# A change to a kernel

A Trainium2 kernel in raw Bass. Each change is traced through the code before it is run; then its result is given, and at the end why.

## The inputs

From the reference program:

~~~python
D_MODEL = 1024
BATCH = 1
SEQ = 512
DEPTH = 2
HEAD_DIM = 64
RET_HEADS = 8
DIL_HEADS = 8
SB_HEADS = D_MODEL // HEAD_DIM
RET_WIDTH = RET_HEADS * HEAD_DIM
DIL_WIDTH = DIL_HEADS * HEAD_DIM
SB_WIDTH = SB_HEADS * HEAD_DIM
HYB_IN = 4 * RET_WIDTH + 3 * DIL_WIDTH
D_FF = 2816
BLOCK = 128
RET_CHUNK = 128
RET_ROPE_THETA = 10000.0
ROPE_THETA = 500000.0
ROPE_DIM = HEAD_DIM // 4
DILATED_PATTERNS = ((128, 1), (512, 4), (2048, 16))
NORM_EPS = 1e-6
GN_EPS = 1e-5
N_EVEN = (DEPTH + 1) // 2
N_ODD = DEPTH // 2
MIX_WIDTH = D_MODEL
POOL_WIDTH = D_MODEL // 2
POOL_WINDOWS = (2, 4, 8, 16)
POOL_GROUPS = len(POOL_WINDOWS)
POOL_GC = POOL_WIDTH // POOL_GROUPS
NSA_HEADS = (MIX_WIDTH - POOL_WIDTH) // HEAD_DIM
KV_GROUPS = 2
HEADS_PER_GROUP = NSA_HEADS // KV_GROUPS
N_BRANCH = 3
CMP_LEN = 32
CMP_STRIDE = 16
SEL_LEN = 64
SEL_TOPN = 16
WINDOW = 512
Q_BLOCK = 128
D_FF_2 = 4 * D_MODEL
ROPE_THETA_2 = 10000.0
EPS = 1e-6
NEG = -1e30
FORCED_SCORE = 1e4
def setup_inputs(seed=0):
    out = dict(first_inputs(seed))
    for name, value in second_inputs(seed + 1).items():
        if name != "x":
            out[name + "_2"] = value
    return out
def setup_inputs(seed=0):
    import zlib
    import numpy as np
    out = dict(_drawn_inputs(seed))
    spreads = {}
    factors = {'ffn1_norm': 3.903,
     'ffn2_norm': 5.185,
     'ret_gn': 6.666,
     'final_norm': 2.67,
     'b_mod_2': 2.736,
     'norm1_2': 6.794,
     'q_norm_2': 8.0,
     'k_norm_2': 8.0}
    for name, (base, spread) in spreads.items():
        noise = np.random.default_rng([zlib.crc32(name.encode()), seed]).standard_normal(out[name].shape)
        drawn = base * np.exp(spread * noise) if base else spread * noise
        out[name] = __import__('jax').numpy.asarray(drawn.astype(out[name].dtype))
    for name, factor in factors.items():
        out[name] = (out[name] * factor).astype(out[name].dtype)
    return out
~~~

## The kernel

This version passes the check below. Parts that the changes do not touch are left out, as marked.

~~~python
from contextlib import ExitStack
import numpy as np
import concourse.bass as bass
from concourse import mybir
ACT = mybir.ActivationFunctionType
ALU = mybir.AluOpType
F32 = mybir.dt.float32
F32R = mybir.dt.float32r
I32 = mybir.dt.int32
X = mybir.AxisListType.X
S = 512
D = 1024
KD = 8
NFF = 22
NFF2 = 32
CUT = 24
NEG = -1e30
UNIT = 2048
NUNIT = 70
NRAW = 3
NHL = 3
HALF = 4
AHEAD = 2
OPR = 0.25
LATE = 25
SMALL = 1024
P_FFN1N, P_MIXN, P_FFN2N, P_FINAL = 0, 16, 32, 48
P_N1, P_N2, P_BMOD, P_PSC, P_C, P_PE = 56, 72, 88, 184, 192, 200
P_COLS = 328
class Count:
    def __init__(self, sem):
        self.sem, self.value = sem, 0
class Queued:
    def __init__(self, engine, issue):
        self.engine, self.issue, self.count, self.step = engine, issue, None, 1
    def then_inc(self, count, step=1):
        self.count, self.step = count, step
        count.value += step
        self.engine.newest = (count.sem, count.value)
        return self.engine.newest
    def play(self, e):
        i = self.issue(e)
        if self.count is not None:
            i.then_inc(self.count.sem, self.step)
class Engine:
    def __init__(self):
        self.queue, self.newest = [], None
    def wait(self, *marks):
        for m in marks:
            if isinstance(m, list):
                self.wait(*m)
            elif m is not None:
                self.put(lambda e, m=m: e.wait_ge(*m))
# ... lines 54 to 56 left out
    def dma(self, count, dst, src):
        return self.put(lambda e: e.dma_start(dst, src)).then_inc(count, 16)
    def mm(self, out, lhsT, rhs, start=True, stop=True):
        return self.put(lambda e: e.matmul(out, lhsT, rhs, start=start, stop=stop))
    def three(self, out, ah, al, bh, bl, start=True, stop=True):
        self.mm(out, ah, bh, start=start, stop=False)
        self.mm(out, ah, bl, start=False, stop=False)
        return self.mm(out, al, bh, start=False, stop=stop)
# ... lines 65 to 70 left out
    def tt(self, out, a, b, op):
        return self.put(lambda e: e.tensor_tensor(out, a, b, op))
    def ts(self, out, a, s, op, s2=None, op2=None):
        if op2 is None:
            return self.put(lambda e: e.tensor_scalar(out, a, s, None, op))
        return self.put(lambda e: e.tensor_scalar(out, a, s, s2, op, op2))
    def stt(self, out, a, s, b, op, op2):
        return self.put(lambda e: e.scalar_tensor_tensor(out=out, in0=a, scalar=s, in1=b, op0=op, op1=op2))
# ... lines 79 to 88 left out
    def fill(self, out, v):
        return self.put(lambda e: e.memset(out, v))
# ... lines 91 to 93 left out
class Marks(dict):
    def __missing__(self, key):
        return None
def f(ap):
    return ap.bitcast(F32)
def tokens(j, n=128):
    return slice(128 * j, 128 * j + n)
def half_rows(par):
    return slice(64 * par, 64 * par + 64), slice(64 - 64 * par, 128 - 64 * par)
def run(gen, *others):
    debt, n = [0.0] * len(others), 0
    while True:
# ... lines 106 to 110 left out
        for i, (g, rate, start) in enumerate(others):
            if n > start:
                debt[i] += rate
            while debt[i] >= 1:
                debt[i] -= 1
                next(g, None)
def chain(*gens):
    for g in gens:
        yield from g
def drain(gen):
    for _ in gen:
        pass
def queue_all(nc, ctx, dram, upto):
    pe, act, dve, pool, sp = (Engine() for _ in range(5))
    def sem(name):
        return Count(ctx.enter_context(nc.semaphore(name)))
    s_dense, s_turn, s_score, s_weigh = sem("s_dense"), sem("s_turn"), sem("s_score"), sem("s_weigh")
    s_cmp, s_sums, s_spread = sem("s_cmp"), sem("s_sums"), sem("s_spread")
# ... lines 129 to 135 stand in the diff
    s_heads, s_dve = sem("s_heads"), sem("s_dve")
    s_sum = sem("s_sum")
    s_scaled, s_kept, s_window, s_fill = sem("s_scaled"), sem("s_kept"), sem("s_window"), sem("s_fill")
    s_raw = [sem(f"s_raw{i}") for i in range(NRAW)]
    s_mod = [sem(f"s_mod{i}") for i in range(2)]
    s_in = iter([sem(f"s_in{i}") for i in range(60)])
    s_out = [sem(f"s_out{i}") for i in range(KD)]
    base = (nc.sbuf_base + 31) // 32 * 32
    size = (nc.sbuf_usable_end - base) // 32 * 32 - 64
    ctx.enter_context(nc.sbuf_tensor("arena", [128, size // 4], F32))
    psum = [ctx.enter_context(nc.psum_tensor(f"bank{i}", [128, 512], F32)) for i in range(8)]
    used = 0
    def fix(name, shape, dt=F32):
        nonlocal used
# ... lines 150 to 156 left out
    res = [fix(f"x{m}", [128, 512]) for m in range(KD)]
    ident = fix("ident", [128, 128])
    onesr = fix("ones", [128, 128], F32R)
    ones = f(onesr[:, :])
    par = fix("par", [128, P_COLS])
# ... lines 162 to 166 left out
    h_var, h_rs, h_rt = (fix(n, [128, 32]) for n in ("var", "rs", "rt"))
    rt2 = fix("rt2", [128, 32])
    R = fix("R", [128, 512])
# ... lines 170 to 174 left out
    n_acc, n_sq = [fix("n_acc", [128, 512])], [[fix(f"n_sq{i}", [128, 512]) for i in range(2)]]
    rc, ms, n_tmp = (fix(n, [128, 4]) for n in ("n_rc", "n_ms", "n_tmp"))
    units = base + used
    n_acc.append(at(64, "n2_acc", [128, 512]))
    n_sq.append([at(65 + i, f"n2_sq{i}", [128, 512]) for i in range(2)])
    rc2, ms2, n_tmp2 = (at(67 + i, n, [128, 4]) for i, n in enumerate(("n2_rc", "n2_ms", "n2_tmp")))
# ... lines 181 to 186 left out
    def rsqrt(out, v, tmp, v_ready):
        root = rt2[0:v.shape[0], 0:v.shape[1]]
        dve.wait(v_ready)
        guess = dve.ts(out.bitcast(I32), v.bitcast(I32), -0.5, ALU.mult, float(0x5F3759DF), ALU.add).then_inc(s_dve)
        dve.wait(guess)
        better = dve.tt(root, out, v, ALU.mult).then_inc(s_dve)
        for i in range(3):
            dve.wait(better)
            step = dve.stt(tmp, root, -0.5, out, ALU.mult, ALU.mult).then_inc(s_dve)
            dve.wait(step)
            if i < 2:
                dve.stt(root, tmp, 1.5, root, ALU.add, ALU.mult)
            better = dve.stt(out, tmp, 1.5, out, ALU.add, ALU.mult).then_inc(s_dve)
        return better
    w_blocks, w_pos, w_last = dram["w"].shape[0], 0, None
    w_came, w_high, w_low, w_done = Marks(), Marks(), Marks(), Marks()
    def fetch(i):
        if i < w_blocks:
            sp.wait(w_low[i - NRAW])
            w_came[i] = sp.dma(s_raw[i % NRAW], w_raw[i % NRAW][:, :], dram["w"][i])
    def split(i):
        if i < w_blocks:
            raw, hi, lo = w_raw[i % NRAW], w_hi[i % NHL], w_lo[i % NHL]
            act.wait(w_came[i], w_done[i - NHL])
            w_high[i] = act.copy_as(hi[:, :], raw[:, :]).then_inc(s_high)
            dve.wait(w_high[i])
            w_low[i] = dve.tt(lo[:, :], raw[:, :], f(hi[:, :]), ALU.subtract).then_inc(s_low)
            fetch(i + NRAW)
    def take(n, splits=True):
        nonlocal w_pos
# ... lines 217 to 227 left out
    def tile_product(out, wh, wl, A, A_ready, k, start, stop, tok=None):
# ... lines 229 to 239 left out
        w_last = pe.mm(out, *low_product, start=False, stop=stop).then_inc(s_dense)
        return w_last
    def gemm_t(b, A, A_ready, ks, free):
        pe.wait(free)
        for i, k in enumerate(ks):
            wh, wl = take(1)
            tile_product(psum[b][:, :], wh, wl, A, A_ready, k, i == 0, i == len(ks) - 1)
            yield
        return w_last
# ... lines 249 to 271 left out
    def gemm_n(A, A_ready, free, each, first=False):
# ... lines 273 to 276 left out
    def tr(b, j, src, n=128):
        rows = src.shape[-1]
        return pe.turn(psum[b][0:rows, n * j:n * j + n], src, ident[0:n, 0:n])
    def parcol(col):
        return par[:, col:col + 1]
    def end():
        return [e.newest for e in (pe, act, dve, pool)]
    def prep(A, A_ready, m, gcol, x_ready, free):
        x, g = res[m][:, :], parcol(gcol + m)
        act.wait(x_ready, free)
        high = act.copy_as(A[m][0][:, :], x, scale=g).then_inc(s_high)
        dve.wait(high)
        low = dve.stt(A[m][1][:, :], x, g, f(A[m][0][:, :]), ALU.mult, ALU.subtract).then_inc(s_low)
        A_ready[m, "high"], A_ready[m] = high, low
        add_square(0, m, x, x_ready)
    R_ready = R_used = spread_done = None
    def diagonals(rc, rc_ready):
        dve.wait(rc_ready, spread_done)
# ... lines 295 to 329 stand in the diff
    def ffn1(place, A, A_ready, after_x, before, banks, mods_done):
        nonlocal R_used
        H, H_ready = place_h[place], Marks()
        tg = [at(60 + i, f"tg{i}_{w_pos}", [128, 512]) for i in range(2)]
        tu = [at(62 + i, f"tu{i}_{w_pos}", [128, 512]) for i in range(2)]
# ... lines 335 to 355 stand in the diff
            if j > 17:
                act.wait(mods_done)
            high[j] = act.copy_as(H[j][0][:, :], u[:, :]).then_inc(s_high)
# ... lines 359 to 364 stand in the diff
            down = yield from gemm_t(4 + m % 2, H, H_ready, range(NFF), added[m - 2])
            added[m] = residual(m, 4 + m % 2, 0.5, down)
            after_x(m, added[m], up)
        return [up_free[NFF - 1], added[7]]
    def modulate(todo, before, done):
        tag = f"{todo[0][0]}{todo[0][1]}"
        raw = [at(52 + 2 * i, f"mod_raw{i}_{tag}", [128, 1024]) for i in range(2)]
        total = at(56, "mod_acc" + tag, [128, 1024])
        h, l = (at(58 + i, f"mod_{'hl'[i]}_{tag}", [128, 512], F32R) for i in range(2))
        junk = at(69, "mod_junk" + tag, [128, 128])
        parts = [(lay, s, k) for lay, s in todo for k in range(KD)]
        came, mac = Marks(), Marks()
        def load(i):
            if i < len(parts):
                lay, s, k = parts[i]
                src = dram["w_mod"][lay, 128 * k:128 * k + 128, 1024 * s:1024 * s + 1024]
                sp.wait(mac[i - 2], before)
                came[i] = sp.dma(s_mod[i % 2], raw[i % 2][:, :], src)
# ... lines 383 to 386 left out
        for lay, s in todo:
            for k in range(KD):
                r, ck = raw[i % 2], cact[:, k:k + 1]
                dve.wait(came[i])
                if k == 0:
                    dve.wait(cact_ready, low)
                    mac[i] = dve.ts(total[:, :], r[:, :], ck, ALU.mult).then_inc(s_mac)
                else:
                    dve.wait(mac[i - 1])
                    mac[i] = dve.stt(total[:, :], r[:, :], ck, total[:, :], ALU.mult, ALU.add).then_inc(s_mac)
# ... lines 397 to 399 left out
            for q in range(2):
# ... lines 401 to 404 left out
                low = dve.tt(l[:, :], part, f(h[:, :]), ALU.subtract).then_inc(s_low)
# ... lines 406 to 409 left out
                product = pe.mm(psum[7][:, :], onesr[:, :], l[:, :], start=False).then_inc(s_spread)
                yield
                for e in range(4):
                    col = 48 * lay + 8 * s + 4 * q + e
                    dve.wait(product, column)
                    column = dve.ttr(junk[:, :], psum[7][:, tokens(e)], ident[:, :], 1.0, 0.0, ALU.mult,
                                     ALU.add, mod[:, col:col + 1]).then_inc(s_column)
# ... lines 417 to 419 left out
            ready = dve.tt(m, m, par[:, P_BMOD + cols:P_BMOD + cols + 8], ALU.add).then_inc(s_rot)
            if s in (1, 4):
# ... lines 422 to 424 left out
                plus = dve.ts(g, m, 1.0, ALU.add).then_inc(s_dve)
                dve.wait(plus)
                ready = dve.tt(g, g, par[:, n:n + 8], ALU.mult).then_inc(s_rot)
# ... lines 428 to 430 left out
    def stack(src, src_ready, j, b, free, q, k2, before):
        bank = psum[b]
        n = 64 * q.shape[1]
        pe.wait(src_ready, free)
        for p in range(n // 128):
            turned = tr(b, p, src[:, tokens(p)]).then_inc(s_turn)
# ... lines 437 to 440 left out
        for par in range(2):
            own, other = half_rows(par)
            high = act.copy_as(q[own, par::2, tok], bt[own]).then_inc(s_high)
            if k2 is not None:
                high = act.copy_as(k2[other, par::2, tok], bt[own]).then_inc(s_high)
        yield
        dve.wait(high, before)
        for par in range(2):
            own, other = half_rows(par)
            low = dve.tt(q[other, par::2, tok], bt[own], f(q[own, par::2, tok]), ALU.subtract).then_inc(s_low)
            if k2 is not None:
                low = dve.tt(k2[own, par::2, tok], bt[own], f(q[own, par::2, tok]), ALU.subtract).then_inc(s_low)
        yield
        return turned, low
    def stacks(tok, tok_ready, free, q, k2, turned, stacked, before, ahead=None):
# ... lines 456 to 461 left out
    def rotate(s, C, Sn, tmp, *ready):
# ... lines 463 to 472 left out
        return dve.tt(s, s, m.rearrange("p (h w) -> p h w", h=nh), ALU.add).then_inc(s_dve)
    def values(j, product, vh, vl, cols, rc, before):
        src = psum[j][:, cols]
        act.wait(product, before)
        if rc is None:
            high = act.copy_as(vh[:, j, :], src).then_inc(s_high)
            dve.wait(high)
            return dve.tt(vl[:, j, :], src, f(vh[:, j, :]), ALU.subtract).then_inc(s_low)
        r = rc[:, j:j + 1]
        high = act.copy_as(vh[:, j, :], src, scale=r).then_inc(s_high)
        dve.wait(high)
        return dve.stt(vl[:, j, :], src, r, f(vh[:, j, :]), ALU.mult, ALU.subtract).then_inc(s_low)
    def head_out(B, B_ready, k, h, b, product, before):
        src = psum[b][0:64, :]
        rows, _ = half_rows(h % 2)
        act.wait(product, before)
        high = act.copy_as(B[k][0][rows, :], src).then_inc(s_high)
        dve.wait(high, before)
        low = dve.tt(B[k][1][rows, :], src, f(B[k][0][rows, :]), ALU.subtract).then_inc(s_low)
# ... lines 492 to 501 left out
    def softmax(items, table, P, PT, banks, before):
        n = len(items)
        score, masked, prob, scaled, turned, high, low, weighed = (Marks() for _ in range(8))
        masked[-2], masked[-1], low[-2], low[-1] = (banks[b] for b in (2, 3, 4, 5))
        out_free = {6: banks[6], 7: banks[7]}
        def scores(i):
# ... lines 508 to 510 left out
            score[i] = pe.mm(psum[b][:, 0:it["n"]], it["q"], it["k2"], start=False).then_inc(s_score)
# ... lines 512 to 555 left out
    def retention(Q, K1, K2, V, qk_ready, v_ready, tri, d, done, before):
# ... lines 557 to 561 left out
        score, causal, high, low, weighed, turned, out, centred, var_ready = (Marks() for _ in range(9))
        averaged, squared = Marks(), Marks()
# ... lines 564 to 591 left out
        def copy_out(i):
            h, k = items[i]
            if k == 3:
                rows, _ = half_rows(h % 2)
# ... lines 596 to 603 left out
        def average(i):
            p, m = i // 8, h_mean[i // 8 % 2]
            if i % 8 == 7:
                dve.wait(turned[p], centred[p - 2])
                total = dve.reduce(m[:, 0:8], heads(psum[6][:, :]), ALU.add).then_inc(s_dve)
# ... lines 609 to 633 left out
    def hybrid(A, A_ready, B, B_ready, after_x, before, banks):
# ... lines 635 to 674 left out
        def scale_decay():
            if not rr_ready:
                dve.wait(rc_ready, rr_came, rope_r_came)
                for which in range(2):
                    for j in range(4):
                        t = dve.ts(rr[:, which, j, :], rr[:, which, j, :], rc[:, j:j + 1], ALU.mult).then_inc(s_dve)
# ... lines 681 to 684 left out
        for _ in range(16):
            next(g)
        rc_ready = stats([banks[1], R_ready])
        run(g)
        bg = rotated_stacks(64, rope_r, q_free, [banks[1], rc_ready], Q, None, q_turned, q_ready, before)
        run(gemm_n(A, A_ready, q_free, scaled(1, q_turned, k_free)), (bg, 1, 3))
        drain(bg)
        bg = rotated_stacks(64, rope_r, k_free, q_ready, K1, K2, k_turned, k_ready, before)
# ... lines 693 to 695 left out
        drain(bg)
# ... lines 697 to 701 left out
        gate = at(60, "ret_gate", [128, 4, 4, 128])
        gate_ready, gate_free = Marks(), Marks()
        def silu(j, product):
            act.wait(product, rc_ready, before)
            gate_free[j] = act.copy_as(gate[:, :, j, :], psum[j][:, :].rearrange("p (a e) -> p a e", a=4), ACT.Silu,
                                       scale=rc[:, j:j + 1]).then_inc(s_copy)
        run(gemm_n(A, A_ready, v_ready, silu), (ret, 1, 6))
        def scale_gate():
            dve.wait(gn_came)
            for j in range(4):
                dve.wait(gate_free[j])
# ... lines 713 to 721 left out
        bg = rotated_stacks(16, rope_d, dq_free, ret_done, Qd, None, q_turned, q_ready, ret_done)
        run(gemm_n(A, A_ready, dq_free, scaled_dil(q_turned, dk_free)), (bg, 1, 3))
        drain(bg)
        bg = rotated_stacks(16, rope_d, dk_free, q_ready, K1d, K2d, k_turned, k_ready, ret_done)
        B = [(at(56 + p, f"ret_out{p}h", [128, 512], F32R), at(60 + p, f"ret_out{p}l", [128, 512], F32R))
             for p in range(4)] + B[4:]
        def retained():
            dve.wait(ret_done)
            var = dve.ts(h_rs[:, :], h_var[:, :], 1.0 / 64, ALU.mult, 1e-5, ALU.add).then_inc(s_dve)
            rstd = rsqrt(h_var[:, :], h_rs[:, :], h_rt[:, :], var)
            low, gated = rstd, Marks()
            def gate_pair(p):
# ... lines 734 to 739 left out
                gated[p] = dve.tt(d[p][:, :], d[p][:, :], g, ALU.mult).then_inc(s_dve)
            gate_pair(0)
            yield
            for p in range(4):
# ... lines 744 to 746 left out
                pe.wait(gated[p], low)
                for j in range(4):
                    turned = tr(7, j, d[p][:, tokens(j)]).then_inc(s_turn)
# ... lines 750 to 754 left out
                low = dve.tt(B[p][1][:, :], psum[7][:, :], f(B[p][0][:, :]), ALU.subtract).then_inc(s_low)
# ... lines 756 to 764 left out
        drain(bg)
# ... lines 766 to 785 left out
        for _ in range(6):
            next(dense)
        banks = {2: v_ready[2], 3: v_ready[3], 4: k_ready, 5: k_ready, 6: k_ready, 7: B_ready[3]}
        before = [ret_done, k_turned[3], dil_table_came]
# ... lines 790 to 797 left out
    def stick(A, A_ready, B, B_ready, after_x, before, banks):
        over, strict = at(63, "sb_over", [128, 512]), small("sb_strict", 0, [128, 128])
        pool.wait(before)
        over_came = pool.dma(next(s_in), over[:, :], dram["sb_over"])
        strict_came = pool.dma(next(s_in), strict[:, :], dram["sb_strict"])
# ... lines 803 to 809 left out
        P = [at(53 + i, f"sb_p{i}", [128, 512]) for i in range(4)]
        PT = [(at(57 + 2 * i, f"sb_pt{i}h", [128, 512], F32R), at(58 + 2 * i, f"sb_pt{i}l", [128, 512], F32R))
              for i in range(3)]
        edge = [pool.fill(b[:, 511:512], 1.0).then_inc(s_fill) for b in N]
        items = []
        product, free, v_ready, k_split, vt_turned, parts = Marks(), Marks(), Marks(), Marks(), Marks(), []
        free[-2] = free[-1] = banks[0]
        score, stay, take, kept, scanned, times, turned, high, low, weighed = (Marks() for _ in range(10))
# ... lines 818 to 831 stand in the diff
            def q_low(par):
                dve.wait(high[par], score[last])
                free[bq] = dve.tt(Q[other[par], par, :], psum[bq % 2][own[par], :], f(Q[own[par], par, :]),
                                  ALU.subtract).then_inc(s_low)
            def k_copy():
                dve.wait(product[bk], R_ready, k_split[p - 1], before)
                free[bk] = dve.tt(kt[:, :], psum[bk % 2][:, :], R[:, :], ALU.mult).then_inc(s_qkv)
            def k_high(par):
                act.wait(free[bk], score[last])
                act.copy_as(K1[own[par], par, :], kt[own[par], :])
                high[par] = act.copy_as(K2[other[par], par, :], kt[own[par], :]).then_inc(s_high)
            def k_low(par):
                dve.wait(high[par], score[last])
                dve.tt(K1[other[par], par, :], kt[own[par], :], f(K1[own[par], par, :]), ALU.subtract)
                k_split[p] = dve.tt(K2[own[par], par, :], kt[own[par], :], f(K1[own[par], par, :]),
                                    ALU.subtract).then_inc(s_low)
            def v_copy():
                nonlocal R_used
                dve.wait(product[bv], vt_turned[p - 1])
                R_used = dve.tt(vt[:, :], psum[bv % 2][:, :], R[:, :], ALU.mult).then_inc(s_qkv)
            def v_turn():
                pe.wait(R_used)
                for j in range(4):
                    vt_turned[p] = tr(bv % 2, j, vt[:, tokens(j)]).then_inc(s_turn)
            rows = lambda v: v[:, :, :].rearrange("p a b -> p (a b)")
            def v_high():
                act.wait(vt_turned[p], weighed[last], before)
                high[0] = act.copy_as(rows(vh), psum[bv % 2][:, :]).then_inc(s_high)
            def v_low():
                dve.wait(high[0], weighed[last])
# ... lines 862 to 873 stand in the diff
            yield from product_and_parts(bv)
            parts.extend([[v_copy], [], [v_turn], [v_high], [v_low]])
            for hh in range(2):
                for j in range(4):
                    items.append(dict(p=p, hh=hh, j=j, n=128 * j + 128, out=6 + hh, v=(vh, vl),
                                      vc=slice(64 * hh, 64 * hh + 64), first=True, last=True))
        def product_and_parts(n):
            for _ in gemm_t(n % 2, A, A_ready, range(KD), free[n - 2]):
# ... lines 882 to 884 left out
        def next_part():
            if parts:
                part = parts.pop(0)
                if part:
                    part[0](*part[1:])
        def scores(i):
# ... lines 891 to 895 left out
            score[i] = pe.mm(psum[b][:, 0:n], q, pr["K2"][:, hh, 0:n], start=False).then_inc(s_score)
        def sig(i):
            n, j, b = items[i]["n"], items[i]["j"], 2 + i % 2
            act.wait(score[i], times[i - 3], edge, rs_ready)
            stay[i] = act.copy_as(N[i % 3][:, 512 - n:511], psum[b][:, 1:n], ACT.Sigmoid,
                                  scale=h_rs[:, 4 + j:5 + j]).then_inc(s_sig)
            act.wait(turned[i - 4])
            take[i] = act.copy_as(P[i % 4][:, 0:n], psum[b][:, 0:n], ACT.Sigmoid, scale=h_rs[:, j:j + 1]).then_inc(s_sig)
# ... lines 904 to 914 left out
        def turn(i):
            pe.wait(times[i], low[i - 2])
            for k in range(items[i]["n"] // 128):
                turned[i] = tr(4 + i % 2, k, P[i % 4][:, tokens(k)]).then_inc(s_turn)
# ... lines 919 to 922 left out
        def part_low(i):
            n, (h, l) = items[i]["n"], PT[i % 3]
            dve.wait(high[i])
            low[i] = dve.tt(l[:, 0:n], psum[4 + i % 2][:, 0:n], f(h[:, 0:n]), ALU.subtract).then_inc(s_low)
# ... lines 927 to 968 left out
    def operand2(A, A_ready, lay, which, before):
# ... lines 970 to 972 left out
        for m in range(KD):
            g = g2[:, 16 * lay + 8 * which + m:16 * lay + 8 * which + m + 1]
            shift, s = modcol(lay, 3 * which, m), tmp[m % 3]
            dve.wait(R_ready, low[m - 3], before)
            normed = dve.stt(s[:, :], res[m][:, :], g, R[:, :], ALU.mult, ALU.mult).then_inc(s_dve)
# ... lines 978 to 980 left out
            low[m] = dve.stt(A[m][1][:, :], s[:, :], shift, f(A[m][0][:, :]), ALU.add, ALU.subtract).then_inc(s_low)
            A_ready[m, "high"], A_ready[m] = high, low[m]
            R_used = normed
            yield
    def ahead(gen):
        for _ in range(AHEAD):
            next(gen)
        return gen
    def mixer2(A, A_ready, B, B_ready, lay, after_x, operand, late, before, banks):
# ... lines 990 to 1004 left out
        T = [at(57 + i, f"rope_g{i}{tag}", [128, 2, 4, 64]) for i in range(3)]
        Q = at(32, "nsa_q" + tag, [128, 8, 512], F32R)
# ... lines 1007 to 1021 left out
        def rms_rotate(tok, n, taken, turns, ready, tmp_free):
            summed, last = Marks(), folded
            for j in range(4):
                s = n_sq[0][j % 2][:, 0:64 * n]
                act.wait(taken[j], summed[j - 2], spread_done)
                squared = act.copy_as(s, tok[j][:, 0:64 * n], ACT.Square).then_inc(s_square)
# ... lines 1028 to 1031 left out
            mean = dve.ts(ss[:, 0:4 * n], ss[:, 0:4 * n], 1.0 / 64, ALU.mult, 1e-6, ALU.add).then_inc(s_dve)
# ... lines 1033 to 1062 left out
        bg = normed_stacks(tokk, 4, k_taken, [(slice(0, 128), T[1]), (slice(128, 256), T[2])], k_rot, before,
# ... lines 1064 to 1118 left out
        def centre(n, src, dst, step, t):
# ... lines 1120 to 1123 left out
            mean = dve.stt(dst[:, 16:512], src[:, 16:512], 1.0 / step, u[:, 16:512], ALU.mult,
# ... lines 1125 to 1217 left out
        def keys_and_gates():
# ... lines 1219 to 1265 left out
            for i in range(4):
                rows = slice(32 * i, 32 * i + 32)
                x = psum[2][rows, 64:192].rearrange("p (g e) -> p g e", g=2)
                cv_ready = dve.tt(Vl[rows, :, i, :], x, f(Vh[rows, :, i, :]), ALU.subtract).then_inc(s_low)
# ... lines 1270 to 1281 left out
        def cmp_mask(j):
            s, m = s3(j), h_mean[j % 2]
            dve.wait(score[j], cmask_came, sc_turned[j - 3], q_turned[3])
            s_free[j] = dve.tt(s, psum[6 + j % 2][:, 0:256].rearrange("p (h n) -> p h n", n=32),
                               cmask[:, j, :].unsqueeze(1).to_broadcast([128, 8, 32]), ALU.add).then_inc(s_mask)
# ... lines 1287 to 1292 left out
        def cmp_share(j):
            s, m = s3(j), h_mean[j % 2]
            dve.wait(prob[j])
            t = dve.reduce(m[:, 0:8], s, ALU.add).then_inc(s_dve)
# ... lines 1297 to 1302 left out
        def cmp_turn(j):
            pe.wait(shared[j], t_free[j - 2])
            for g in range(2):
                sc_turned[j] = tr(4 + j % 2, g, sc[j % 3][:, tokens(g)]).then_inc(s_turn)
            x = psum[4 + j % 2][:, 0:256].rearrange("p (g t) -> p g t", g=2)
            act.wait(sc_turned[j])
            t_high[j] = act.copy_as(pch[:, :, tokens(j)], x).then_inc(s_high)
        def cmp_low(j):
            x = psum[4 + j % 2][:, 0:256].rearrange("p (g t) -> p g t", g=2)
            dve.wait(t_high[j])
            pc_ready[j] = t_free[j] = dve.tt(pcl[:, :, tokens(j)], x, f(pch[:, :, tokens(j)]),
                                             ALU.subtract).then_inc(s_low)
# ... lines 1315 to 1323 left out
        bg = chain(keys_and_gates(), compressed())
# ... lines 1325 to 1329 left out
        def add_compressed(g, h, o, j):
            pe.wait(cv_ready, pc_ready[j])
            return pe.three(psum[o][0:64, tokens(j)], Vh[:, g, h % 4, :], Vl[:, g, h % 4, :], pch[:, g, tokens(j)],
                            pcl[:, g, tokens(j)], False, True).then_inc(s_weigh)
# ... lines 1334 to 1364 left out
        before = [a_free, table_came]
        free = {2: cv_ready, 3: u_ready[3], 4: pc_ready[3], 5: pc_ready[3], 6: s_free[3], 7: s_free[3]}
# ... lines 1367 to 1373 left out
    def ffn2(A, A_ready, lay, after_x, before, banks):
        places = place_h[16]
        u = [at(64 + i, f"relu{i}_{lay}", [128, 512]) for i in range(4)]
        high, low, relu, n = Marks(), Marks(), Marks(), 0
        h_free = before
        def squared_relu(b, i, product):
# ... lines 1380 to 1388 left out
            low[n] = dve.tt(H[i][1][:, :], y[:, :], f(H[i][0][:, :]), ALU.subtract).then_inc(s_low)
# ... lines 1390 to 1392 left out
        for start, count in ((0, CUT), (CUT, NFF2 - CUT)):
            H, H_ready = places[0:count], Marks()
            j = 0
            if start == 0:
                yield from gemm_quad(A, A_ready, [banks[0], banks[1], banks[1], banks[1]],
                                     lambda i, product: squared_relu(i, i, product))
                j = 4
            for j in range(j, count):
                product = yield from gemm_t(j % 4, A, A_ready, range(KD), relu[j % 4])
                squared_relu(j % 4, j, product)
            for m in range(KD):
                product = yield from gemm_t(4 + m % 2, H, H_ready, range(count), added[m - 2])
                added[m] = residual(m, 4 + m % 2, modcol(lay, 5, m), product)
                if start:
                    after_x(m, added[m], w_last)
            added[-2], added[-1] = added[6], added[7]
            h_free = product
        return [relu[3], added[7]]
    def store(m, x_ready):
        sp.wait(x_ready)
        return sp.dma(s_out[m], dram["out"][m], res[m][:, :])
# ... lines 1414 to 1437 stand in the diff
        return lambda m, x_ready, free: prep(B, B_ready, m, gcol, x_ready, free)
    def finish(m, x_ready, free):
        x = res[m][:, :]
        squared = add_square(0, m, x, x_ready)
        dve.wait(squared)
        t = dve.ts(x, x, parcol(P_FINAL + m), ALU.mult).then_inc(s_dve)
        add_square(1, m, x, t)
    def square(m, x_ready, free):
        add_square(0, m, res[m][:, :], x_ready)
    for lay in range(2):
        done, B, B_ready = [], (a0, a16)[lay], Marks()
        mods = modulate([(lay, s) for s in range(3)], before, done)
        banks = run(ffn1(16 * lay, A, A_ready, to(B, B_ready, P_MIXN + 8 * lay), before, banks, done),
                    (mods, 0.16, 0))
        before = end()
# ... lines 1453 to 1455 left out
        A, A_ready = a16, Marks()
        banks = run(mixer(B, B_ready, a0, Marks(), to(A, A_ready, P_FFN2N + 8 * lay), before, banks))
        before = end()
        if upto == f"b{lay}":
            return result()
        done, B, B_ready = [], a16, Marks()
        mods = modulate([(lay, s) for s in range(3, 6)], before, done)
        after = finish if lay else to(B, B_ready, P_FFN1N + 8)
# ... lines 1464 to 1475 stand in the diff
    spread(diagonals(rc2, both))
    operand = ahead(operand2(A, A_ready, 0, 0, before))
    def normalise():
        nonlocal R_used
        rc_ready = rsqrt(rc[:, :], ms[:, :], n_tmp[:, :], t)
        diag = diagonals(rc, rc_ready)
        yield
        yield
        spread(diag)
        yield
        pool.wait(R_ready)
        for m in range(KD):
            R_used = pool.tt(res[m][:, :], res[m][:, :], R[:, :], ALU.mult).then_inc(s_scaled)
    if upto == "d":
        drain(operand)
        drain(normalise())
        return result()
    for lay in range(2):
        before = end()
        late = chain() if lay else normalise()
        banks = run(mixer2(A, A_ready, a0, Marks(), lay, square, operand, late, before, banks))
# ... lines 1497 to 1504 stand in the diff
            break
        banks = run(ffn2(A, A_ready, lay, square, before, banks), (operand, OPR, 0))
# ... lines 1507 to 1514 stand in the diff
    run(ffn2(A, A_ready, 1, lambda m, x_ready, free: stored.append(store(m, x_ready)), before, banks),
        (operand, OPR, 0))
    return result(stored)
def program(nc, dram, upto=None):
    with ExitStack() as ctx:
        pe, act, dve, pool, sp, stored = queue_all(nc, ctx, dram, upto)
        block = ctx.enter_context(nc.Block())
        @block.tensor
        def _(e):
            pe.play(e)
        @block.scalar
        def _(e):
            act.play(e)
        @block.vector
        def _(e):
            dve.play(e)
        @block.gpsimd
        def _(e):
            pool.play(e)
        @block.sync
        def _(e):
            sp.play(e)
            for sem, value in stored:
                e.wait_ge(sem, value)
# ... lines 1539 to 1544 left out
def pack_weights(i):
# ... lines 1546 to 1566 left out
    for l in range(2):
# ... lines 1568 to 1587 left out
        t1, t2 = tiles_t(i["w_ff1_2"][l]), tiles_t(i["w_ff2_2"][l])
# ... lines 1589 to 1600 left out
def tables():
# ... lines 1602 to 1610 left out
    up, down = np.exp(t[:, None] * g), np.exp(-t[:, None] * g) / 8
# ... lines 1612 to 1632 left out
def pack(i):
# ... lines 1634 to 1645 left out
    par = [col(i["ffn1_norm"][l]) for l in range(2)]
# ... lines 1647 to 1658 left out
def kernel(**inputs):
# ... lines 1660 to 1663 left out
    dram = {k: nc.dram_tensor("in_" + k, v.shape, mybir.dt.from_np(v.dtype), kind="ExternalInput").ap()
            for k, v in arrays.items()}
    dram["out"] = nc.dram_tensor("out", (8, 128, 512), F32, kind="ExternalOutput").ap()
# ... lines 1667 to 1669 left out
~~~

## The check

Each version is built for the chip and then run in the instruction-level simulator with its race detector on. The run must end, and the outputs must be finite and agree with the reference within bounds. A version can fail by a data race, a semaphore race, a deadlock, NaN or inf, wrong values, a read of memory that it has not written, or a refusal by the build. The simulator fills memory that was never written with NaN and refuses most reads of bytes that still belong to an earlier tile. The race detector takes semaphore waits and drains, with what follows from them, as order. Queue order serves between TensorE's matmuls and transposes, except in the row-tile case below; on another engine it does not order a compute instruction's write after an earlier compute instruction's read, whatever the distance. It also counts as data races, when nothing orders them, two engines on one PSUM bank and 32-partition quadrant, reads included; two matmuls from different row tiles of one tiling mode into one bank and quadrant; and two Pool instructions in which different Q7 cores both read or both write the same 16 partitions, the cores being counted from each operand's start partition. A wait on an engine's compute instruction covers its earlier compute instructions. Most reads of SBUF or PSUM bytes last written under another tensor's name are refused, padding included.

## Change 1, to the kernel above

~~~diff
--- before.py
+++ after.py
@@ -129,7 +129,7 @@
     s_high, s_square, s_silu = sem("s_high"), sem("s_square"), sem("s_silu")
     s_exp, s_sig, s_row, s_relu = sem("s_exp"), sem("s_sig"), sem("s_row"), sem("s_relu")
     s_cact, s_copy = sem("s_cact"), sem("s_copy")
-    s_low, s_sum7, s_res, s_gate = sem("s_low"), sem("s_sum7"), sem("s_res"), sem("s_gate")
+    s_low, s_res, s_gate = sem("s_low"), sem("s_res"), sem("s_gate")
     s_up, s_gate_up, s_mac, s_column = sem("s_up"), sem("s_gate_up"), sem("s_mac"), sem("s_column")
     s_rot, s_mask, s_centre, s_var = sem("s_rot"), sem("s_mask"), sem("s_centre"), sem("s_var")
     s_qkv, s_scan, s_times, s_taps = sem("s_qkv"), sem("s_scan"), sem("s_times"), sem("s_taps")
@@ -295,35 +295,40 @@
         return [dve.ts(n_sq[0][1][:, tokens(j)], ident[:, :], rc[:, j:j + 1], ALU.mult).then_inc(s_dve) for j in range(4)]
     def spread(diag):
         nonlocal R_ready, spread_done
-        pe.wait(R_ready)
+        pe.wait(R_ready, ident_came)
         for j in range(4):
             pe.wait(diag[j])
             spread_done = pe.mm(psum[6][:, tokens(j)], ones, n_sq[0][1][:, tokens(j)]).then_inc(s_spread)
         act.wait(spread_done, R_used)
         R_ready = act.copy_as(R[:, :], psum[6][:, :]).then_inc(s_row)
-    summed, counted = [Marks(), Marks()], [None, None]
+    summed, counted = [Marks(), Marks()], [Marks(), Marks()]
     def add_square(n, m, x, x_ready):
         a, s = n_acc[n], n_sq[n][m % 2]
         if m == 0:
-            act.wait(x_ready, counted[n])
+            act.wait(x_ready, counted[n][6])
             squared = summed[n][0] = act.copy_as(a[:, :], x, ACT.Square).then_inc(s_square)
         else:
-            act.wait(x_ready, summed[n][m - 2] if m > 1 else spread_done)
+            act.wait(x_ready, summed[n][m - 2] if m > 1 else [spread_done, counted[n][7]])
             squared = act.copy_as(s[:, :], x, ACT.Square).then_inc(s_square)
-            e, sums = (pool, s_sum) if m < 7 else (dve, s_sum7)
-            e.wait(squared, summed[n][m - 1])
-            summed[n][m] = e.tt(a[:, :], a[:, :], s[:, :], ALU.add).then_inc(sums)
+            if m == 7:
+                summed[n][m] = squared
+            else:
+                pool.wait(squared, summed[n][m - 1])
+                summed[n][m] = pool.tt(a[:, :], a[:, :], s[:, :], ALU.add).then_inc(s_sum)
         return squared
     def count(n, free):
-        pe.wait(summed[n][7], free)
-        for j in range(4):
-            counted[n] = pe.mm(psum[6 + n][:, j:j + 1], n_acc[n][:, tokens(j)], ones[:, 0:1]).then_inc(s_sums)
+        for m, b, squares in ((6, 6 + n, n_acc[n]), (7, 4 + n, n_sq[n][1])):
+            pe.wait(summed[n][m], free)
+            for j in range(4):
+                counted[n][m] = pe.mm(psum[b][:, j:j + 1], squares[:, tokens(j)], ones[:, 0:1]).then_inc(s_sums)
         return counted[n]
+    def mean(ms, n, eps, total):
+        dve.wait(total[6])
+        t = dve.ts(ms[:, :], psum[6 + n][:, 0:4], 1.0 / D, ALU.mult, eps, ALU.add).then_inc(s_dve)
+        dve.wait(total[7], t)
+        return dve.stt(ms[:, :], psum[4 + n][:, 0:4], 1.0 / D, ms[:, :], ALU.mult, ALU.add).then_inc(s_dve)
     def stats(free):
-        total = count(0, free)
-        dve.wait(total)
-        mean = dve.ts(ms[:, :], psum[6][:, 0:4], 1.0 / D, ALU.mult, 1e-6, ALU.add).then_inc(s_dve)
-        return rsqrt(rc[:, :], ms[:, :], n_tmp[:, :], mean)
+        return rsqrt(rc[:, :], ms[:, :], n_tmp[:, :], mean(ms, 0, 1e-6, count(0, free)))
     def residual(m, b, scale, product):
         dve.wait(product)
         return dve.stt(res[m][:, :], psum[b][:, :], scale, res[m][:, :], ALU.mult, ALU.add).then_inc(s_res)
@@ -335,21 +340,14 @@
         gate_free, up_free, product, high, low = (Marks() for _ in range(5))
         gate_free[-2], up_free[-2] = banks
         gate_free[-1] = up_free[-1] = banks[1]
-        for j in range(NFF):
-            bg, bu = 2 * (j % 2), 2 * (j % 2) + 1
-            gate = yield from gemm_t(bg, A, A_ready, range(KD), gate_free[j - 2])
-            if j == 0:
-                rc_ready = stats([banks[1], R_ready])
-            up = yield from gemm_t(bu, A, A_ready, range(KD), up_free[j - 2])
-            if j == 0:
-                spread(diagonals(rc, rc_ready))
+        def gated(j, gate, up):
             g, u = tg[j % 2], tu[j % 2]
             dve.wait(gate, R_ready, product[j - 2], before)
-            gate_free[j] = dve.tt(g[:, :], psum[bg][:, :], R[:, :], ALU.mult).then_inc(s_gate)
+            gate_free[j] = dve.tt(g[:, :], psum[2 * (j % 2)][:, :], R[:, :], ALU.mult).then_inc(s_gate)
             act.wait(gate_free[j])
             silu = act.copy_as(g[:, :], g[:, :], ACT.Silu).then_inc(s_silu)
             dve.wait(up, high[j - 2], low[j - 2])
-            up_free[j] = dve.tt(u[:, :], psum[bu][:, :], R[:, :], ALU.mult).then_inc(s_up)
+            up_free[j] = dve.tt(u[:, :], psum[2 * (j % 2) + 1][:, :], R[:, :], ALU.mult).then_inc(s_up)
             dve.wait(silu, up_free[j])
             product[j] = dve.tt(u[:, :], u[:, :], g[:, :], ALU.mult).then_inc(s_gate_up)
             act.wait(product[j], before)
@@ -359,6 +357,19 @@
             dve.wait(high[j])
             low[j] = dve.tt(H[j][1][:, :], u[:, :], f(H[j][0][:, :]), ALU.subtract).then_inc(s_low)
             H_ready[j] = low[j]
+        first = None
+        for j in range(NFF):
+            gate = yield from gemm_t(2 * (j % 2), A, A_ready, range(KD), gate_free[j - 2])
+            if j == 0:
+                rc_ready = stats([banks[1], R_ready])
+            if j == 1:
+                spread(diagonals(rc, rc_ready))
+                gated(0, *first)
+            up = yield from gemm_t(2 * (j % 2) + 1, A, A_ready, range(KD), up_free[j - 2])
+            if j == 0:
+                first = gate, up
+            else:
+                gated(j, gate, up)
         R_used = up_free[NFF - 1]
         added = Marks({-2: banks[1], -1: banks[1]})
         for m in range(KD):
@@ -818,14 +829,22 @@
         out_free = {6: banks[1], 7: banks[1]}
         for i in (-2, -1):
             take[i] = low[i] = banks[1]
-        rs_ready = None
+        rs_ready = diag = None
         def project(p):
-            nonlocal rs_ready, R_used
+            nonlocal R_used
             pr, last = pairs[p % 2], 8 * (p - 1) - 1
             Q, K1, K2, vh, vl = (pr[n] for n in ("Q", "K1", "K2", "vh", "vl"))
             bq, bk, bv = (3 * p + i for i in range(3))
             own, other = zip(half_rows(0), half_rows(1))
             high = Marks()
+            def scales():
+                nonlocal rs_ready, diag
+                rc_ready = stats([banks[1], R_ready])
+                diag = diagonals(rc, rc_ready)
+                dve.wait(rc_ready)
+                t = dve.ts(h_rs[:, 0:4], rc[:, :], 0.125, ALU.mult).then_inc(s_dve)
+                dve.wait(t)
+                rs_ready = dve.ts(h_rs[:, 4:8], rc[:, :], -0.125, ALU.mult).then_inc(s_dve)
             def q_high(par):
                 act.wait(product[bq], score[last], before)
                 high[par] = act.copy_as(Q[own[par], par, :], psum[bq % 2][own[par], :]).then_inc(s_high)
@@ -862,12 +881,7 @@
                 v_ready[p] = free[bv] = dve.tt(rows(vl), psum[bv % 2][:, :], f(rows(vh)), ALU.subtract).then_inc(s_low)
             yield from product_and_parts(bq)
             if p == 0:
-                rc_ready = stats([banks[1], R_ready])
-                spread(diagonals(rc, rc_ready))
-                dve.wait(rc_ready)
-                t = dve.ts(h_rs[:, 0:4], rc[:, :], 0.125, ALU.mult).then_inc(s_dve)
-                dve.wait(t)
-                rs_ready = dve.ts(h_rs[:, 4:8], rc[:, :], -0.125, ALU.mult).then_inc(s_dve)
+                parts.extend([[scales], [], [], [lambda: spread(diag)]])
             parts.extend([[q_high, 0], [q_high, 1], [q_low, 0], [q_low, 1]])
             yield from product_and_parts(bk)
             parts.extend([[k_copy], [k_high, 0], [k_high, 1], [k_low, 0], [k_low, 1]])
@@ -1414,24 +1428,33 @@
     def result(stored=None):
         return pe, act, dve, pool, sp, stored or [store(m, end()) for m in range(KD)]
     a0, a16 = place_a[0], place_a[16]
-    x_came = [sp.dma(next(s_in), res[0][:, :], dram["x"][0])]
-    par_came = act.dma(next(s_in), par[:, :], dram["par"])
+    ones_ready = pool.fill(ones, 1.0).then_inc(s_fill)
+    x_came = Marks()
+    def load_x(e, m):
+        x_came[m] = e.dma(next(s_in), res[m][:, :], dram["x"][m])
+    par_came = pool.dma(next(s_in), par[:, :], dram["par"])
+    load_x(sp, 0)
     fetch(0)
-    for m in range(1, KD):
-        x_came.append((act if m % 2 else sp).dma(next(s_in), res[m][:, :], dram["x"][m]))
-    ident_came = act.dma(next(s_in), ident[:, :], dram["ident"])
-    ones_ready = pool.fill(ones, 1.0).then_inc(s_fill)
+    load_x(sp, 1)
+    load_x(pool, 2)
+    load_x(sp, 3)
+    fetch(1)
+    load_x(pool, 4)
+    load_x(sp, 5)
+    load_x(pool, 6)
+    load_x(sp, 7)
+    ident_came = pool.dma(next(s_in), ident[:, :], dram["ident"])
+    fetch(2)
     A, A_ready = a0, Marks()
     act.wait(par_came)
     for m in range(KD):
         if m == 1:
-            fetch(1)
             split(0)
-            fetch(2)
+        if m == 6:
             split(1)
         prep(A, A_ready, m, P_FFN1N, x_came[m], None)
     cact_ready = act.copy_as(cact[:, :], par[:, P_C:P_C + KD], ACT.Silu).then_inc(s_cact)
-    pe.wait(ones_ready, ident_came)
+    pe.wait(ones_ready)
     dve.wait(ident_came)
     before, banks = None, [None, None]
     def to(B, B_ready, gcol):
@@ -1464,12 +1487,9 @@
         banks = run(ffn1(16, A, A_ready, after, before, banks, done), (mods, 0.16, 0))
         A, A_ready = B, B_ready
         before = end()
-    count(0, R_ready)
-    total = count(1, before)
-    dve.wait(total)
-    t = dve.ts(ms[:, :], psum[6][:, 0:4], 1.0 / D, ALU.mult, 1e-6, ALU.add).then_inc(s_dve)
-    dve.wait(t)
-    t2 = dve.ts(ms2[:, :], psum[7][:, 0:4], 1.0 / D, ALU.mult).then_inc(s_dve)
+    sums = count(0, R_ready), count(1, before)
+    t = mean(ms, 0, 1e-6, sums[0])
+    t2 = mean(ms2, 1, 0.0, sums[1])
     dve.wait(t2)
     t2 = dve.stt(ms2[:, :], ms[:, :], 1e-6, ms2[:, :], ALU.mult, ALU.add).then_inc(s_dve)
     both = rsqrt(rc2[:, :], ms2[:, :], n_tmp2[:, :], t2)
@@ -1497,8 +1517,7 @@
         before = end()
         if upto == f"e{lay}":
             return result()
-        rc_ready = stats([before, R_ready])
-        spread(diagonals(rc, rc_ready))
+        spread(diagonals(rc, stats([before, R_ready])))
         A_ready = Marks()
         operand = ahead(operand2(A, A_ready, lay, 1, before))
         if lay == 1:
@@ -1507,8 +1526,7 @@
         if upto == "f0":
             return result()
         before = end()
-        rc_ready = stats([R_ready])
-        spread(diagonals(rc, rc_ready))
+        spread(diagonals(rc, stats([R_ready])))
         A_ready = Marks()
         operand = ahead(operand2(A, A_ready, 1, 0, before))
     stored = []
~~~

### Trace

1. Hunks in order.
 - Semaphores: `s_sum7` goes.
 - `spread` gains a PE wait on `ident_came`. `add_square` drops the seventh add. `count` sums `n_acc` into bank 6+n and `n_sq[n][1]` into bank 4+n. `mean` is new and `stats` is built on it.
 - `ffn1`: the elementwise body becomes `gated(j, gate, up)`. `spread` and `gated(0)` move behind gate product 1.
 - `stick`: the statistics become part `scales`, and `spread(diag)` a later part.
 - Start: x, par and ident loads move from ACT to SP and Pool, fetch and split order shifts, and PE's `ident_came` wait moves.
 - Final statistics use `mean` twice. The last two hunks only inline `rc_ready`.

2. `s_sum7`. Its printed uses are the declaration and `add_square`; both go. `s_sum` is now incremented by Pool only, in sequence, so its values stay single-engine.

3. `add_square` and `n_sq[n][1]`.
 - m=0: ACT writes `n_acc` after `counted[n][6]`, the last PE read of it. That read waited for Pool's add of m=6.
 - m=1: ACT writes `n_sq[n][1]` after `[spread_done, counted[n][7]]`. `wait` recurses into lists and skips None.
 - m=2 and m=3 wait `summed[0]` and `summed[1]`. m=7 waits `summed[5]`, the Pool add that read slot 1. m=7 then records `summed[7] = squared`, with no add.
 - Pool's m=6 add waits `squared` and `summed[5]`, so `n_acc` holds squares 0..6 and slot 1 holds square 7. The total is complete.
 Question: does `hybrid`, which shows no `spread`, leave slot 1 unprotected for the next m=1? An old `spread_done` would not cover the count's read, but `counted[n][7]` does.

4. Is slot 1 overwritten by `diagonals` while PE still counts it? `diagonals` waits `rc_ready`, which comes out of `rsqrt` behind `dve.wait(total[7], t)`. `total[7]` is the last of the four matmuls that read the slot, so the read is over. `rms_rotate` writes `n_sq[0]` behind `spread_done`, later still on PE.

5. `mean`. The first instruction reads bank 6+n columns 0:4 after `total[6]`; the second reads bank 4+n after `total[7], t`. While DVE reads bank 6, PE may write bank 4: different banks. The `stt` has one PSUM tensor and one SBUF tensor, which the Trainium skill's PSUM page allows (at most one PSUM tensor input for VectorE). `ms` written in place is ordered by the wait on `t`. Older reads of `ms` in `rsqrt` were covered by its `dve.wait(better)`. Arithmetic: acc/D + eps, plus sq7/D. Correct.

6. Bank 4 is the new resource: is it free at every `count(0)`?
 - `ffn1`: `banks[1]` is also what frees banks 4 and 5 for the down product (`added = Marks({-2: banks[1], ...})`), and at the first call nothing preceded it.
 - `hybrid` and `stick`: `banks[1]` again. In `stick` the same mark guards `low[-2]` for the transposes into bank 4.
 - After `mixer2`: `before` covers all engines.
 - After `ffn2`, with only `R_ready`, and in the final `count(0, R_ready)`: the bank 4 group waits `summed[0][7]`, an ACT square that waited `added[7]`. That DVE instruction lies after `added[6]`, the last reader of bank 4, and a wait covers earlier ones.
 Bank 5 with n=1: `before` covers it.

7. Who writes bank 4 after `mean` reads it? In `ffn1` the down product needs `H_ready[0]`, a DVE mark after the mean. Where `spread` follows, PE waits `diag[j]`, which is after `rc_ready`. In `hybrid` the first stacks get `[banks[1], rc_ready]` as free; the bank number is in omitted lines, but later work on other banks depends on those stacks. In `stick`, `turn` waits `times[i]`, produced from probabilities that waited `rs_ready`. Closed.

8. `ffn1` by hand.
 - j=0: gate in bank 0, `stats`, up in bank 1, `first` stored.
 - j=1: gate in bank 2 behind `banks[1]`, `spread`, `gated(0)` sets `gate_free[0]` and `up_free[0]`, up in bank 3, `gated(1)`.
 - j=2: gate into bank 0 waits `gate_free[0]`, already recorded; up into bank 1 waits `up_free[0]`.
 - j=21: ordinary, `up_free[21]` exists for `R_used`.
 `gated` reads `R_ready` after `spread` has set it. In the gap between `stats` and `spread` the modulation generator uses bank 7 and units 52 to 59 and 69; it touches neither slot 1 nor bank 6.

9. `stick`. Parts for p=0 during product bk: scales, empty, empty, spread, q_high 0, q_high 1, q_low 0, q_low 1: eight. `gemm_t` yields KD = 8 times. Product bv = 2 takes bank 0 behind `free[0]`, set by the last q_low. Is that mark recorded in time? Only if one part runs per yield; those loop lines are left out, and eight is exactly the count that such a loop consumes. `k_copy` then follows `spread` in list order and sees the new `R_ready`. `diag` and `rs_ready` live in `stick`, with `nonlocal` in `scales`; `sig` runs only for items added after project 0. ACT's copy of bank 6 precedes q_high in its queue, and every wait names an instruction queued earlier, so no cycle arises.

10. Start. `ones` fill is first on Pool, and PE waits `ones_ready`. All eight x tiles load once, each with its own semaphore; par and ident likewise. `prep` waits `x_came[m]` on ACT, and DVE follows through `high`. Fetches 0, 1, 2 go out in order, and `split(0)` queues fetch 3 behind `w_low[0]`. Split order 0, 1 is kept. PE's first printed use of `ident` is a transpose in the mixer, after the first `spread` with `ident_came`; modulation uses `ident` on DVE, which still waits.

11. Final statistics. `t` from the first `mean` stays the name that `normalise` uses. `dve.wait(t2)` covers the earlier write of `ms`. Units 64 to 66 are not taken by `ffn1`'s tiles (60 to 63) or the modulation, so `n2_sq[1]` still holds square 7 when it is counted.

12. Nothing closes against the change. The riskiest new access is the count into bank 4 with the square left in `n_sq[n][1]`; `summed[0][7]` and `dve.wait(total[7], t)` close it. The residual doubt is the part pacing in `stick`, in omitted lines. The forecast is a pass.

Verdict before the run: it passes the check (chance of passing: 85 in 100).

### Result

The version passed the check.

## Why change 1 passed

A near version failed with a data race:

~~~text
PsumBankConflict: PSUM bank conflict (core 0): DVE READ(bank7) and the earlier PE WRITE(bank7) both use PSUM bank 7, partitions 0-31, and nothing orders them: the earlier instruction is PE instruction #9550 and engine DVE is only synchronized with PE instructions through #9536.
Prior Instruction I-17492 :  PE Matmult out=[dt.float32@bank7_set:[[512, 128], [1, 512]]] in=[dt.float32r@ones_58_set:[[128, 128], [0, 4], [1, 128]], dt.float32r@ones_58_set:[[128, 128], [1, 128]]] start_tensor_calc=True stop_tensor_calc=True tile_size=(128, 128) tile_position=(0, 0) 
[cut]
~~~

From that version to this one (the hunks that bear on the fault; 6 others are left out):

~~~diff
--- before.py
+++ after.py
@@ -21,9 +21,4 @@
 NHL = 3
 HALF = 4
-CK0 = 0
-CKW = 0
-CK1 = 8
-CK2 = 10
-CK3 = 10
 AHEAD = 2
 OPR = 0.25
@@ -204,8 +199,4 @@
             better = dve.stt(out, tmp, 1.5, out, ALU.add, ALU.mult).then_inc(s_dve)
         return better
-    def keep_clock(n, b=7):
-        many = onesr[:, :].unsqueeze(1).to_broadcast([128, 4, 128])
-        for _ in range(n):
-            pe.mm(psum[b][:, :].rearrange("p (a c) -> p a c", a=4), onesr[:, :], many)
     w_blocks, w_pos, w_last = dram["w"].shape[0], 0, None
     w_came, w_high, w_low, w_done = Marks(), Marks(), Marks(), Marks()
@@ -330,8 +317,6 @@
                 summed[n][m] = pool.tt(a[:, :], a[:, :], s[:, :], ALU.add).then_inc(s_sum)
         return squared
-    def count(n, free, idle=False):
+    def count(n, free):
         for m, b, squares in ((6, 6 + n, n_acc[n]), (7, 4 + n, n_sq[n][1])):
-            if idle and m == 7:
-                keep_clock(CK1)
             pe.wait(summed[n][m], free)
             for j in range(4):
@@ -1504,5 +1488,5 @@
         A, A_ready = B, B_ready
         before = end()
-    sums = count(0, R_ready), count(1, before, True)
+    sums = count(0, R_ready), count(1, before)
     t = mean(ms, 0, 1e-6, sums[0])
     t2 = mean(ms2, 1, 0.0, sums[1])
~~~

The place most easily broken is the early read of a half-finished count. `mean` now waits only `total[6]` and reads bank 6+n while PE may still be issuing the second group. That is safe because the tuple `((6, 6 + n, n_acc[n]), (7, 4 + n, n_sq[n][1]))` sends the second group to bank 4+n, so the last of the four m=6 matmuls is PE's last write to bank 6+n before the read.

The near version put `keep_clock(CK1)` between the groups, and `keep_clock` defaults to `b=7`. In `count(1, before, True)` bank 6+n is bank 7, so eight 512-column matmuls of ones write the bank that `dve.wait(total[6])` has just released. The message fits: DVE was synchronized through PE #9536, while PE #9550, with `ones` as both operands and 512 columns out, wrote bank 7. The two indices are 14 apart, more than these eight matmuls, so #9550 itself may come from another `keep_clock` call in a left-out hunk. The DVE instruction is cut off; likely it is the first read in `mean(ms2, 1, 0.0, sums[1])`. The matmuls, with start set, would also replace the sums in columns 0:4.

The deciding rule is in the message and the Trainium skill's PSUM page: two engines must not touch one bank and quadrant unordered. Bank 4 is free before its count by `banks[1]`, by `before` after `mixer2`, or by the m=7 square, which follows the last residual read.

On a chip. No chip run of this version is shown, and a pass in the simulator leaves that open.

The trace in hindsight. The forecast was right. Step 5 decided it: the first read waits `total[6]`, and the work PE may still be doing goes to another bank; steps 4 and 6 close slot 1 and bank 4. Recounts agree: eight parts in `stick` before product bv, eight x loads, banks 0 to 3 in `ffn1`, and last bank 4 reader `added[6]`. Step 9's part pacing and step 7's bank for the first `hybrid` stacks rested on left-out lines; the pass settles both for the simulator's check. Step 5 treated the early read for n=0 (banks 6 and 4); the near version likely failed at the n=1 instance, bank 7, which the same reasoning covers.

To carry over. When a reader's wait is moved up to the first of two matmul groups, check that nothing PE issues after that group writes the bank being read without first waiting for that read, filler matmuls and every value of the bank index included.
